# A change to a kernel

A Trainium2 kernel in raw Bass. Each change is traced through the code before it is run; then its result is given, and at the end why.

## The inputs

From the reference program:

~~~python
D_MODEL = 1024
BATCH = 1
SEQ = 512
DEPTH = 1
CHUNK = 64
MIX_WIDTH = D_MODEL
LRU_WIDTH = MIX_WIDTH // 2
ATT_WIDTH = MIX_WIDTH - LRU_WIDTH
LRU_BLOCKS = 8
LRU_BLOCK_W = LRU_WIDTH // LRU_BLOCKS
CONV_W = 4
LRU_C = 8.0
ATT_HEADS = 8
ATT_HEAD_DIM = ATT_WIDTH // ATT_HEADS
Q_BLOCK = 128
D_FF = -(-8 * D_MODEL // (3 * 256)) * 256
IN_COLS = 2 * LRU_WIDTH + 3 * ATT_WIDTH
EPS = 1e-6
GRID_W = 64
HEAD_DIM = 64
NA_HEADS = 8
NA_KH_MAX = 8
NA_KW = 16
NA_QBLK = 16
NA_BAND = 2 * NA_KW
NA_W = NA_HEADS * HEAD_DIM
GQA_HEADS = 8
GQA_KV_HEADS = 2
GQA_QBLK = 128
ROPE_THETA = 10000.0
GQA_Q_W = GQA_HEADS * HEAD_DIM
GQA_KV_W = GQA_KV_HEADS * HEAD_DIM
MEM_TOKENS = 256
MEM_HEADS = 4
MEM_HEAD_DIM = 128
MEM_W = MEM_HEADS * MEM_HEAD_DIM
N_BRANCH = 3
BRANCH_WIDTH = 512
GATE_W = N_BRANCH * D_MODEL
IN_W = 3 * NA_W + GQA_Q_W + 2 * GQA_KV_W + MEM_W + GATE_W
N_EXPERTS = 16
EC_CAPACITY_FACTOR = 2
D_FF_EXPERT = 1024
LN_EPS = 1e-5
RMS_EPS = 1e-6
NEG_INF = -1e30
def setup_inputs(seed=0):
    out = dict(first_inputs(seed))
    for name, value in second_inputs(seed + 1).items():
        if name != "x":
            out[name + "_2"] = value
    return out
def setup_inputs(seed=0):
    import zlib
    import numpy as np
    out = dict(_drawn_inputs(seed))
    spreads = {}
    factors = {'b_rg': 8.0,
     'b_ig': 8.0,
     'b_gate_2': 8.0,
     'na_rpb_2': 28.167,
     'gqa_q_gain_2': 8.0,
     'gqa_k_gain_2': 8.0,
     'ln2_b_2': 2.751}
    for name, (base, spread) in spreads.items():
        noise = np.random.default_rng([zlib.crc32(name.encode()), seed]).standard_normal(out[name].shape)
        drawn = base * np.exp(spread * noise) if base else spread * noise
        out[name] = __import__('jax').numpy.asarray(drawn.astype(out[name].dtype))
    for name, factor in factors.items():
        out[name] = (out[name] * factor).astype(out[name].dtype)
    return out
~~~

## The kernel

This version passes the check below. Parts that the changes do not touch are left out, as marked.

~~~python
from contextlib import ExitStack
import numpy as np
import concourse.bass as bass
from concourse import mybir
P = 128
S = 512
D = 1024
KT = D // P
TT = S // P
UC = 256
DFF = 2816
E = 16
CAP = 64
DFE = 1024
M = 256
QE = 4
RS = 8
ALPHA = 2.0 ** 0.25
NEG = -1e30
F32 = mybir.dt.float32
F32R = mybir.dt.float32r
U32 = mybir.dt.uint32
ALU = mybir.AluOpType
ACT = mybir.ActivationFunctionType
AX = mybir.AxisListType.X
C_ID, C_LT, C_NEG, C_NAM, C_ONE, C_TC = 0, 128, 256, 384, 480, 608
C_EPS6, C_EPS5, C_COS, C_SIN, C_IOTA = 612, 613, 614, 742, 870
C_N1 = C_IOTA
C_N = C_IOTA + S
V_GMIX, V_GFFN, V_CW, V_CB, V_BRG, V_BIG, V_LAM, V_GLRU, V_GATT, V_BG, V_GQ = 0, 8, 16, 32, 36, 40, 44, 48, 52, 56, 80
V_N = 80 + 128
class Step:
    def __init__(self, kind, counts, after=None, kw=None, dst=None, src=None,
                 u=None, w=None, c0=0, K=KT, mode=None, evac=None, nt=S, row0=0, who=(), r0=0,
                 dh=None, dl=None, nf=0, T=TT, scale=None, perm=False, f32=False, const=1.0, n0=0,
                 d=0, grow=None, rows=None,
                 att=None, h=0, half=0, n=0, qt=(), nkt=(), a=None):
        self.kind, self.counts, self.after, self.kw, self.dst, self.src = kind, counts, after, kw, dst, src
        self.u, self.w, self.c0, self.K, self.mode, self.evac = u, w, c0, K, mode, evac
        self.nt, self.row0, self.who, self.r0 = nt, row0, who, r0
        self.dh, self.dl, self.nf, self.T, self.scale = dh, dl, nf, T, scale
        self.perm, self.f32, self.const, self.n0 = perm, f32, const, n0
        self.d, self.grow, self.rows = d, grow, rows
        self.att, self.h, self.half, self.n, self.qt, self.nkt, self.a = att, h, half, n, qt, nkt, a
        self.c = self.o = None
def number(plan):
    at = {}
    for st in plan:
        st.at = dict(at)
        for s, n in st.counts.items():
            at[s] = at.get(s, 0) + n
        st.end = dict(at)
    return at
def build(nc, x, w_in, w_out, w_ffn_in, w_ffn_out, mem, w_in2, w_memkv, w_branch, w_out2, w_router,
# ... lines 55 to 57 left out
    def at(name, kb, shape, dt=F32):
        return nc.alloc_sbuf_tensor_at(name, shape, dt, offset=base + int(kb * 1024), align_bytes=32)
    def sem(name):
        return ctx.enter_context(nc.semaphore(name))
    XH = at("XH", 0, [P, KT, S], F32R)
    XL = at("XL", 16, [P, KT, S], F32R)
    YSQ = at("YSQ", 24, [P, 4, S])
    X2T = at("X2T", 0, [P, KT, S])
    WH = at("WH", 32, [P, 2, KT * UC], F32R)
    WL = at("WL", 48, [P, 2, KT * UC], F32R)
    AH = at("AH", 64, [P, KT, S], F32R)
    AL = at("AL", 80, [P, KT, S], F32R)
    XN = at("XN", 64, [P, TT, D])
    MH = at("MH", 144.5, [P, KT, M], F32R)
    ML = at("ML", 152.5, [P, KT, M], F32R)
    LX = at("LX", 64, [P, 4, 3 + S])
    LTH = at("LTH", 64, [P, 4, S])
    LG = at("LG", 72.25, [P, 4, S])
    LC = at("LC", 80.5, [P, 4, S])
    LI = at("LI", 88.5, [P, 4, S])
    YL_ = at("YL_", 80.5, [P, 4, S])
    SE = at("SE", 64, [P, 2, 2, S])
    SP_ = at("SP_", 72, [P, 2, S])
    SC = at("SC", 92, [P, 2, S])
    RBC = at("RBC", 78, [P, S])
    YH2 = at("YH2", 64, [P, 4, S], F32R)
    YL2 = at("YL2", 80, [P, 4, S], F32R)
    SN = at("SN", 64, [P, 2, 2, M])
    TMP = at("TMP", 189.5, [P, 4, S])
    VN = at("VN", 72, [P, TT, 512])
    GQT = at("GQT", 88, [P, TT, 512])
    R0 = 96.5
    LR = at("LR", R0 + 40, [P, 4, S])
    MEMT = at("MEMT", R0 + 40, [P, 2, D])
    RAW = at("RAW", R0, [P, 2, KT * UC])
    RING = at("RING", R0, [P, RS, 2048])
    QT = at("QT", R0 + 16, [P, 4, S])
    KTT = at("KTT", R0 + 24, [P, 4, S])
    VT = at("VT", R0 + 32, [P, TT, 512])
    YT = at("YT", R0 + 40, [P, TT, 512])
    FG = at("FG", R0 + 16, [P, 2, S])
    FP = at("FP", R0 + 20, [P, 2, S])
    VB = at("VB", R0 + 32, [P, 4, 2, 512])
    QG = at("QG", R0 + 16, [P, 4, S])
    KG = at("KG", R0 + 24, [P, 2, S])
    QM = at("QM", R0 + 32, [P, 4, S])
    RT = at("RT", R0 + 24, [P, 3, 640])
    GFIN = at("GFIN", R0 + 16, [P, D])
    LNR = at("LNR", 64, [P, 2, D])
    GT = at("GT", R0 + 44, [P, 2, S])
    MG = at("MG", R0 + 48, [P, KT, S])
    KD = at("KD", R0 + 40, [P, TT, 256])
    X = at("X", 160.5, [P, TT, D])
    B48 = at("B48", 160.5, [P, 8, 8, 48])
    CST = at("CST", 176.5, [P, C_N1])
    VEC = at("VEC", 180, [P, V_N])
    ST = at("ST", 181, [P, 128])
    MKT = at("MKT", 181.5, [P, 4, M])
    MV = at("MV", 185.5, [P, 2, 512])
    PB = at("PB", 189.5, [P, 2, 2, S])
    PT = at("PT", 197.5, [P, 4, 256])
    KVT = at("KVT", 201.5, [P, TT, 256])
    BD = at("BD", 201.5, [P, 2, 4, P])
    YN = at("YN", 72, [P, TT, 512])
    IDB = at("IDB", 0, [P, E * CAP])
    OHT = at("OHT", 4, [P, TT, QE * CAP], F32R)
    XS = at("XS", 8, [P, KT, QE, CAP])
    SS = at("SS", 24, [P, 2, S], F32R)
    HT = at("HT", 28, [P, 2, KT, CAP])
    GUS = at("GUS", 36, [CAP, 4 * 512])
    LOH = at("LOH", 44, [CAP, 4 * 512])
    SG = at("SG", 52, [CAP, DFE])
    YHM = at("YHM", 56, [P, 2, D], F32R)
    YLM = at("YLM", 197.5, [P, 2, D], F32R)
    IOTA = at("IOTA", 205.5, [P, S])
    GCOL = at("GCOL", 180.8125, [P, E])
    ICOL = at("ICOL", 180.875, [P, E])
    LN2R = at("LN2R", 0, [P, 2, D])
    AF = at("AF", 56, [E, S])
    VAL = at("VAL", 58, [E, 2 * CAP])
    IDX = at("IDX", 58.5, [E, 2 * CAP])
    IDU = at("IDU", 59, [E, CAP], U32)
    WR = at("WR", 60, [P, KT, E])
    LGT = at("LGT", 61, [P, TT, E])
    X2H = at("X2H", 64, [P, TT, D], F32R)
    X2L = at("X2L", 80, [P, TT, D], F32R)
    ps = [ctx.enter_context(nc.psum_tensor(f"bank{i}", [P, 512], F32)) for i in range(8)]
    LIN, SB, TR, PV = ps[0:3], ps[3:5], ps[5:7], ps[7]
    TXB = [TR[0], TR[1], SB[0], SB[1]]
    ident = CST[:, C_ID:C_ID + P]
    ones = CST[:, C_ONE:C_ONE + P]
    def vec(c, n=1):
        return VEC[:, c:c + n]
# ... lines 151 to 157 left out
    consts_in, mem_in, rows_in, b48_in, xre_in, out_in, bd_in, bd0, moe_in = (
        sem(n) for n in "consts_in mem_in rows_in b48_in xre_in out_in bd_in bd0 moe_in".split())
    xd = nc.dram_tensor("x_saved", (S, D), F32, kind="Internal").ap().rearrange("(t p) d -> p t d", p=P)
    win_rpb = nc.dram_tensor("win_rpb", (16, 120, 48), F32, kind="Internal").ap()
# ... lines 162 to 164 left out
    def wait(e, name, values, less=0):
        v = values.get(name, 0) - less
        if v > 0:
            e.wait_ge(s[name], v)
    plan = []
    units, results, txs = [], [], []
    narrow = []
    lin_of, prev_of = [], []
    def add(kind, counts, **kw):
        st = Step(kind, counts, **kw)
        plan.append(st)
        return st
    def unit(w, c0, K, mode, evac, dst=None, src="x", nt=S, row0=0, **kw):
        nres = 2 if mode == "F" else nt // 256
        sh = []
        for r in range(nres):
            if evac == "ffn":
                sh.append("act" if r == 0 else "dve")
            elif evac in ("accX", "mixX", "branch"):
                sh.append("dve")
            elif evac in ("gate", "naq", "scaled"):
                sh.append("act")
            else:
                sh.append("act" if (r + len(units)) % 2 else "dve")
        counts = dict(w_hi=1, w_lo=1, res=nres, evA=sh.count("act"), evD=sh.count("dve"))
        if evac == "ffn":
            counts.update(act_hi=1, act_lo=1)
        st = add("unit", counts, u=len(units), w=w, c0=c0, K=K, mode=mode, evac=evac, dst=dst, src=src,
                 nt=nt, row0=row0, who=sh, r0=len(results), kw=kw)
        units.append(st)
        for r in range(nres):
            b = (len(results) if not lin_of else lin_of[-1] + 1) % (2 if narrow else 3)
            prev_of.append(max((i for i, c in enumerate(lin_of) if c == b), default=None))
            lin_of.append(b)
            results.append((st, r))
        return st
    def tx(src, dh, dl, nf, T, scale=None, perm=False, f32=False, const=1.0, **kw):
        st = add("tx", dict(tx_ps=nf, tx_hi=nf, tx_lo=0 if f32 else nf), src=src, dh=dh, dl=dl, nf=nf,
                 T=T, scale=scale, perm=perm, f32=f32, const=const, n0=len(txs), kw=kw)
        txs.extend([st] * nf)
        return st
    def rms(src, dst, d, grow=None, **kw):
        return add("rms", dict(sd=1, rc=1, nrm=TT), src=src, dst=dst, d=d, grow=grow, kw=kw)
    atts = []
    def attention(kind, heads, halves, fill, after):
        n = heads * halves
        mine = []
        per = len(fill) / n
        done = 0
        narrow.append(True)
        def s_step(i):
            h, half = divmod(i, halves)
            a = add("S", dict(qk=2), att=kind, h=h, half=half, n=len(atts), after=after, r0=len(results))
            a.counts.update(dict(e_ab=2) if kind == "stick" else dict(mx=2))
            a.qt = [2 * half, 2 * half + 1]
            a.nkt = [q + 1 for q in a.qt] if kind == "stick" else [4, 4] if kind == "gqa" else [2, 2]
            mine.append(a)
            atts.append(a)
        def w_step(i):
            add("W", dict(st_d=2), a=mine[i])
        def x_step(i):
            add("X", dict(p=2), a=mine[i])
        def t_step(i):
            add("T", dict(tr=1), a=mine[i])
        def c_step(i):
            mine[i].c = add("C", dict(ptA=1, ptD=int(mine[i].nkt[1] > 2)), a=mine[i])
        def o_step(i):
            mine[i].o = add("O", dict(pv=1, o=1), a=mine[i])
        turn = (((x_step, 2), (s_step, 0), (o_step, 3), (t_step, 2), (c_step, 2), (w_step, 0)) if kind == "stick" else
                ((c_step, 2), (s_step, 0), (o_step, 2), (x_step, 1), (t_step, 1)))
        for i in range(n + max(lag for _, lag in turn)):
            for f, lag in turn:
                if 0 <= i - lag < n:
                    f(i - lag)
            while done < len(fill) and done < per * (i + 1):
                fill[done]()
                done += 1
        narrow.clear()
        return mine[-1].o
    win, win2 = w_in[0], w_in2[0]
    rms(X, XN, D, ready=x_in)
    tx(XN, XH, XL, KT, TT, scale=V_GMIX, feeds="x")
# ... lines 247 to 270 left out
    last = attention("stick", 8, 2, fill, qkv)
    rms(YT, YT, 512, after=last)
    tx(YT, XH[:, 4:8], XL[:, 4:8], 4, TT, scale=V_GATT, k0=4, feeds="x")
    for j in range(4):
        unit(w_out[0], UC * j, KT, "T", "accX")
    rms(X, XN, D, after=plan[-1])
    tx(XN, XH, XL, KT, TT, scale=V_GFFN, feeds="x")
    for f0, nf in ((0, 8), (8, 8), (16, 6)):
        for f in range(f0, f0 + nf):
            unit(w_ffn_in[0], P * f, KT, "F", "ffn", f=f - f0)
        for j in range(4):
            unit(w_ffn_out[0], UC * j, nf, "T", "accX", src="a", row0=P * f0)
    fin = rms(X, X, D, grow=GFIN, after=plan[-1])
    save = add("save", dict(saved=16))
    txx = tx(X, XH, XL, KT, TT, norm=fin)
    for j in range(2):
        unit(win2, UC * j, KT, "F", "naq", dst=lambda r, j=j: QT[:, 2 * j + r, :])
    for j in range(2):
        unit(win2, 512 + UC * j, KT, "F", "copy", dst=lambda r, j=j: KTT[:, 2 * j + r, :])
# ... lines 290 to 301 left out
    def gate(g, j):
        return lambda: unit(win2, 2816 + D * g + UC * j, KT, "F", "gate", g=g, j=j)
    def branch(g, j):
        return lambda: unit(w_branch[0, g], UC * j, 4, "F", "branch", src="y", g=g, j=j)
# ... lines 306 to 314 left out
    tx(GQT, QG, None, 4, TT, f32=True, const=0.125)
    tx(KD, KG, None, 2, TT, f32=True)
# ... lines 317 to 326 left out
        gate(2, j)()
        branch(2, j)()
    add("msplit", dict(ms_hi=KT, ms_lo=KT), after=plan[-1])
    for j in range(4):
        unit(w_out2[0], UC * j, KT, "T", "mixX")
    last_mix = plan[-1]
    ln1 = add("ln", dict(ms=1, sd=1, rc=1, nrm=TT), rows=LNR, after=plan[-1])
    tx2 = tx(X, X2T, None, KT, TT, f32=True, norm=ln1)
    router = add("router", dict(lgp=1, xal=TT))
    total = number(plan)
    res_shares = []
    a = d = 0
    for st, r in results:
# ... lines 340 to 344 left out
    for st in txs:
# ... lines 346 to 348 left out
    SRC = {"x": (XH, XL), "m": (MH, ML), "a": (AH, AL), "y": (YH2, YL2)}
    def bank_free(e, st, n):
        if prev_of[n] is not None:
            evacuated(e, prev_of[n])
        if lin_of[n]:
            wait(e, "st_d", st.at)
        if lin_of[n] == 2:
            wait(e, "mx", st.at)
            wait(e, "p", st.at)
    class Chain:
        def __init__(self, e, name):
            self.e, self.s, self.n = e, sem(name), 0
        def link(self, ins):
            ins.then_inc(self.s, 1)
            self.n += 1
            self.e.wait_ge(self.s, self.n)
        def sign(self, ins):
            ins.then_inc(self.s, 1)
            self.n += 1
            return self.n
        def need(self, value):
            self.e.wait_ge(self.s, value)
    def pieces(a, b):
        bank = TR[b][:, :].rearrange("p (k q) -> p k q", k=2)
        if a.nkt[0] >= 2 * b + 2:
            return [(PT[:, 2 * b:2 * b + 2, :], bank)]
        return [(PT[:, 2 * b, :], bank[:, 0, :]), (PT[:, 2 * b + 1, P:], bank[:, 1, P:])]
# ... lines 376 to 382 left out
    def score_bank(a, j):
        return ps[score_banks[2 * a.n + j]]
    def evacuated(e, n):
        a, d = res_shares[n]
        if a:
            e.wait_ge(s["evA"], a)
        if d:
            e.wait_ge(s["evD"], d)
    def score_bank_free(e, a, j):
        for n in range(a.r0 - 1, -1, -1):
# ... lines 393 to 403 left out
    def shaped(st, bank):
        if st.mode == "F":
            return bank[:, :st.nt]
        return bank[:, :].rearrange("p (t c) -> p t c", t=2)
    def rope_views():
        return (RT[:, 0, :].rearrange("p (h c) -> p h c", h=10),
                RT[:, 1, :].rearrange("p (i h c) -> p i h c", i=2, h=10),
                RT[:, 2, :].rearrange("p (i h c) -> p i h c", i=2, h=10))
    def rotate(engine, link, t, two, i, factors, op):
        xn = rope_views()[0]
        for n, col in enumerate(factors):
            f = CST[:, col + 32 * t:col + 32 * t + 32].unsqueeze(1).to_broadcast([P, 10, 32])
            ins = engine.tensor_tensor(two[:, n], xn[:, :, n::2], f, ALU.mult)
        link(ins)
        q = GQT[:, t, :].rearrange("p (h c) -> p h c", h=8)
        engine.tensor_tensor(q[:, :, i::2], two[:, 0, 0:8], two[:, 1, 0:8], op)
        for dup in range(2):
            kd = KD[:, t, :].rearrange("p (g u c) -> p g u c", g=2, u=2)[:, :, dup, i::2]
            ins = engine.tensor_tensor(kd, two[:, 0, 8:10], two[:, 1, 8:10], op)
        return ins
    def tokens_first(st, f, bank, dst):
        t, g = divmod(f, 2)
        return bank.rearrange("p (f c) -> p f c", c=P), dst[:, 4 * g:4 * g + 4, t * P:t * P + P]
    def layer_norm_act(act, end):
        wait(act, "ms", end)
        nc.scalar.activation(ST[:, 4:8], ST[:, 97:105:2], ACT.Sqrt,
                             bias=CST[:, C_EPS5:C_EPS5 + 1]).then_inc(s["sd"], 1)
    def layer_norm_stats(link, tiles):
        V = nc.vector
        for t in tiles:
            V.bn_stats(ST[:, 48 + 12 * t:54 + 12 * t], X[:, t, 0:512])
            link(V.bn_stats(ST[:, 54 + 12 * t:60 + 12 * t], X[:, t, 512:1024]))
    def layer_norm_dve(dve, link, end, rows_, landed, value, tiles=range(TT)):
        V = nc.vector
        layer_norm_stats(link, tiles)
        for t in range(TT):
            ins = V.bn_aggr(ST[:, 96 + 2 * t:98 + 2 * t],
                            ST[:, 48 + 12 * t:60 + 12 * t].rearrange("p (i c) -> p i c", i=2))
        ins.then_inc(s["ms"], 1)
        wait(dve, "sd", end)
        V.reciprocal(ST[:, 8:12], ST[:, 4:8]).then_inc(s["rc"], 1)
        wait(dve, "rc", end)
        wait(dve, "ms", end)
        dve.wait_ge(landed, value)
        for t in range(TT):
            link(V.scalar_tensor_tensor(X[:, t, :], X[:, t, :], ST[:, 96 + 2 * t:97 + 2 * t],
                                        rows_[:, 0, :], ALU.subtract, ALU.mult))
            V.scalar_tensor_tensor(X[:, t, :], X[:, t, :], ST[:, 8 + t:9 + t],
                                   rows_[:, 1, :], ALU.mult, ALU.add).then_inc(s["nrm"], 1)
    QUADS, CH = E // QE, 24
# ... lines 454 to 456 left out
    GU = [LIN[0], LIN[1], LIN[2], PV]
    XG = [SB[0], SB[1], GU[2], GU[3]]
    YB = [SB, TR]
    HB = TR[0]
    gu_v = w_gu[0].rearrange("e (k p) f -> p (e k) f", p=P)
    dn_v = w_down[0].rearrange("e (i k p) d -> p (e i) k d", k=2, p=P)
    def quads(e, body):
        body(0, True, False)
        with e.Fori(1, QUADS - 1) as p:
            body(p, False, False)
        body(QUADS - 1, False, True)
# ... lines 468 to 492 left out
    def experts_pool(pool):
        pool.wait_ge(gth, 4 * QUADS)
        for i in range(2):
            pool.dma_start(LN2R[:, i, :], rows[3 + i].partition_broadcast(P)).then_inc(rows2_in, 16)
    def experts_act(act, chain):
        A = nc.scalar.activation
# ... lines 499 to 506 left out
        def outputs(x, e):
            for h in range(2):
                A(YHM[:, e, 512 * h:512 * h + 512], YB[e][h][:, :], ACT.Copy,
                  scale=GCOL[:, bass.ds(x, 1)]).then_inc(yh, 1)
        def body(p, first, last):
            for n in range(2 * CH):
# ... lines 513 to 544 left out
    def experts_dve(dve, chain):
        V, link = nc.vector, chain.link
# ... lines 547 to 574 left out
        def outputs(x, e):
            for h in range(2):
                dve.wait_ge(yh, 2 * x + h + 1)
                c = slice(512 * h, 512 * h + 512)
                V.scalar_tensor_tensor(YLM[:, e, c], YB[e][h][:, :], GCOL[:, bass.ds(x, 1)],
                                       YHM[:, e, c].bitcast(F32), ALU.mult, ALU.subtract).then_inc(yl, 1)
        def one_hot_tokens(p):
            for t in range(TT):
                ins = V.tensor_scalar(OHT[:, t, :], IDB[:, bass.ds(p * QE * CAP, QE * CAP)],
                                      CST[:, C_TC + t:C_TC + t + 1], None, ALU.is_equal)
            ins.then_inc(oht, 1)
        def accumulate(g, k):
            dve.wait_ge(sct, 8 * g + k + 1)
            xs = X[:, k // 2, 512 * (k % 2):512 * (k % 2) + 512]
            V.tensor_tensor(xs, TR[k % 2][:, :], xs, ALU.add).then_inc(acc, 1)
        def body(p, first, last):
            for n in range(2 * CH):
# ... lines 592 to 626 left out
    def affinities(t):
        nc.tensor.wait_ge(s["tx_hi"], tx2.at["tx_hi"] + 2 * t + 2)
        for k in range(KT):
            ins = nc.tensor.matmul(PV[:, E * t:E * t + E], X2T[:, k, t * P:t * P + P], WR[:, k, :],
                                   start=k == 0, stop=k == KT - 1)
        if t == TT - 1:
            ins.then_inc(s["lgp"], 1)
    def experts_pe(pe):
        T = nc.tensor
# ... lines 636 to 651 left out
        def gather(p):
            pe.wait_ge(oht, p + 1)
            for d in range(KT):
                o = XG[d // 2][:, d % 2 * 256:d % 2 * 256 + 256]
                for t in range(TT):
                    T.matmul(o, X2H[:, t, d * P:d * P + P], OHT[:, t, :], start=t == 0, stop=False)
                    ins = T.matmul(o, X2L[:, t, d * P:d * P + P], OHT[:, t, :], start=False, stop=t == TT - 1)
                if d % 2:
                    ins.then_inc(gth, 1)
        def scatter(g, k, experts):
            t, c = slice(k // 2 * P, k // 2 * P + P), slice(512 * (k % 2), 512 * (k % 2) + 512)
            if k == 0:
                pe.wait_ge(yh, 2 * experts)
                pe.wait_ge(yl, 2 * experts)
                pe.wait_ge(ssr, g + 1)
            if k >= 2:
                pe.wait_ge(acc, 8 * g + k - 1)
            for e in range(2):
                T.matmul(TR[k % 2][:, :], SS[:, e, t], YHM[:, e, c], start=e == 0, stop=False)
                ins = T.matmul(TR[k % 2][:, :], SS[:, e, t], YLM[:, e, c], start=False, stop=e == 1)
            ins.then_inc(sct, 1)
# ... lines 673 to 728 left out
    def _(sp):
        for t in range(TT):
            sp.dma_start(X[:, t, :], xv[t]).then_inc(x_in[t], 16)
        for st in plan:
            if st.kind == "unit":
                u, K = st.u, st.K
                if u >= 2:
                    sp.wait_ge(s["w_lo"], u - 1)
                dst = RAW[:, u % 2, :K * UC].rearrange("p (k c) -> p k c", c=UC)
                if st.evac == "ffn":
                    for g in range(2):
                        src = st.w[:, g * DFF + st.c0:g * DFF + st.c0 + P].rearrange("(k p) c -> p k c", p=P)
                        sp.dma_start(dst[:, :, g * P:g * P + P], src).then_inc(raw_in[u % 2], 16)
                else:
                    src = st.w[st.row0:st.row0 + K * P, st.c0:st.c0 + UC].rearrange("(k p) c -> p k c", p=P)
                    for h in range(2):
                        kk = slice(h * K // 2, (h + 1) * K // 2)
                        sp.dma_start(dst[:, kk, :], src[:, kk, :]).then_inc(raw_in[u % 2], 16)
                if u == 1:
# ... lines 748 to 751 left out
    def _(pool):
# ... lines 753 to 761 left out
        for st in plan:
            if st is fin:
                wait(pool, "evD", st.at)
                pool.dma_start(GFIN[:, :], rows[0].partition_broadcast(P)).then_inc(rows_in, 16)
            elif st.kind == "save":
                wait(pool, "nrm", st.at)
# ... lines 768 to 776 left out
            elif st is ln1:
                wait(pool, "ms_lo", st.at)
                for i in range(2):
                    pool.dma_start(LNR[:, i, :], rows[1 + i].partition_broadcast(P)).then_inc(rows_in, 16)
            elif st is router:
                for t in range(TT):
# ... lines 783 to 791 left out
            elif st is txx:
                wait(pool, "saved", st.at)
                wait(pool, "tx_lo", st.end)
                pool.wait_ge(win_in, 16 * 16)
                for r in range(8):
                    src = bass.AP(win_rpb.tensor, (7 - r) * 48, [[120 * 48, 16], [15 * 48, 8], [1, 8 * 48]])
                    pool.dma_start(B48[r::8, :, :, :].rearrange("p h r j -> p h (r j)"), src).then_inc(b48_in, 16)
            elif st is band:
                wait(pool, "evA", st.at)
                wait(pool, "evD", st.at)
                for cb, bs in enumerate((0, 8, 24, 32)):
                    for b in range(2):
# ... lines 804 to 807 left out
    def _(act):
        chain = Chain(act, "act_chain")
        link = chain.link
        A = nc.scalar.activation
# ... lines 812 to 815 left out
        def split_hi(u):
            if u >= len(units):
                return
            n = units[u].K * UC
            act.wait_ge(raw_in[u % 2], 32 * (u // 2 + 1))
            if u >= 2:
                act.wait_ge(s["res"], units[u - 1].r0)
            A(WH[:, u % 2, :n], RAW[:, u % 2, :n], ACT.Copy).then_inc(s["w_hi"], 1)
        def evacuate(st):
            for r, who in enumerate(st.who):
                n = st.r0 + r
                bank = LIN[lin_of[n]]
                if st.evac == "ffn" and r == 1:
                    act.wait_ge(s["evD"], res_shares[n][1])
                    f = st.kw["f"]
                    A(AH[:, f, :], FP[:, f % 2, :], ACT.Copy).then_inc(s["act_hi"], 1)
# ... lines 832 to 836 left out
                elif st.evac == "gate":
                    wait(act, "evD", st.at)
                    ins = A(GT[:, r, :], bank[:, :], ACT.Sigmoid,
                            bias=vec(V_BG + 8 * st.kw["g"] + 2 * st.kw["j"] + r))
# ... lines 841 to 865 left out
        def exponentials(a):
# ... lines 867 to 871 left out
            for j in range(2):
                nk = a.nkt[j] * P
                if a.att == "stick":
                    act.wait_ge(s["st_d"], 2 * n + j + 1)
                    A(PB[:, n % 2, j, :nk], SE[:, n % 2, j, :nk], ACT.Exp).then_inc(s["p"], 1)
                else:
                    act.wait_ge(s["mx"], a.at.get("mx", 0) + j + 1)
# ... lines 879 to 882 left out
        for st in plan:
# ... lines 884 to 887 left out
            elif k == "tx":
                for f in range(st.nf):
                    act.wait_ge(s["tx_ps"], st.n0 + f + 1)
                    src, dst = TXB[(st.n0 + f) % 4][:, :st.T * P], st.dh[:, f, :]
                    if "norm" in st.kw:
# ... lines 893 to 896 left out
                    scale = st.const if st.scale is None else vec(st.scale + f)
                    A(dst, src, ACT.Copy, scale=scale).then_inc(s["tx_hi"], 1)
            elif k == "rms":
                for t in range(TT):
                    if "ready" in st.kw:
                        act.wait_ge(st.kw["ready"][t], 16)
                    elif st.src is YT:
                        wait(act, "o", st.at)
                    else:
                        wait(act, "evD", st.at, int(t < 2))
                    if st.dst is YT:
                        dump = PB[:, t // 2, t % 2, :]
                    else:
                        dump = XN[:, t, :] if t >= 2 or "ready" in st.kw else PB[:, t, :, :].rearrange("p a b -> p (a b)")
                    ins = A(dump, st.src[:, t, :], ACT.Square, accum_out=ST[:, t:t + 1])
                link(ins)
                A(ST[:, 4:8], ST[:, 0:4], ACT.Sqrt, scale=1.0 / st.d, bias=eps6).then_inc(s["sd"], 1)
                if "ready" in st.kw:
                    split_hi(0)
            elif k == "ln":
# ... lines 917 to 940 left out
            elif k == "lsquare":
                act.wait_ge(s["lrec"], 1)
                wait(act, "res", st.after.end)
                A(YSQ[:, :, :], YL_[:, :, :], ACT.Square).then_inc(s["ysq"], 1)
            elif k == "lnorm":
                act.wait_ge(s["ysum"], 1)
                A(RBC[:, :], LIN[0][:, :], ACT.Sqrt, scale=1.0 / 512, bias=eps6).then_inc(s["ysd"], 1)
                act.preload_act_table_set("natural_log_exp_and_others")
            elif k == "lsplit":
                act.wait_ge(s["yn"], 1)
                for c in range(4):
                    A(XH[:, c, :], YL_[:, c, :], ACT.Copy, scale=vec(V_GLRU + c)).then_inc(s["yhi"], 1)
            elif k == "rope":
                act.wait_ge(s["rms_q"], st.half + 1)
# ... lines 955 to 968 left out
            elif k == "msplit":
                wait(act, "evD", st.at)
                wait(act, "res", st.at)
                for f in range(KT):
# ... lines 973 to 975 left out
    def _(dve):
        chain = Chain(dve, "dve_chain")
        link = chain.link
        V = nc.vector
        dve.wait_ge(consts_in, 32)
        def split_lo(u):
            if u >= len(units):
                return
            n = units[u].K * UC
            dve.wait_ge(s["w_hi"], u + 1)
            V.tensor_tensor(WL[:, u % 2, :n], RAW[:, u % 2, :n], WH[:, u % 2, :n].bitcast(F32),
                            ALU.subtract).then_inc(s["w_lo"], 1)
        def evacuate(st):
            for r, who in enumerate(st.who):
                if who != "dve":
                    continue
                n = st.r0 + r
                bank = LIN[lin_of[n]]
                dve.wait_ge(s["res"], n + 1)
                if st.evac in ("accX", "mixX"):
                    xs = X[:, 2 * r:2 * r + 2, st.c0:st.c0 + UC]
                if st.evac == "ffn":
                    f = st.kw["f"]
                    dve.wait_ge(s["evA"], res_shares[n][0])
                    V.tensor_tensor(FP[:, f % 2, :], bank[:, :], FG[:, f % 2, :], ALU.mult).then_inc(s["evD"], 1)
                    dve.wait_ge(s["evD"], res_shares[n][1])
                    dve.wait_ge(s["act_hi"], st.end["act_hi"])
                    V.tensor_tensor(AL[:, f, :], FP[:, f % 2, :], AH[:, f, :].bitcast(F32),
                                    ALU.subtract).then_inc(s["act_lo"], 1)
                elif st.evac == "accX":
                    V.tensor_tensor(xs, shaped(st, bank), xs, ALU.add).then_inc(s["evD"], 1)
                elif st.evac == "mixX":
                    dve.wait_ge(xre_in, 16)
                    V.scalar_tensor_tensor(xs, xs, ALPHA, shaped(st, bank), ALU.mult, ALU.add).then_inc(s["evD"], 1)
                    if st is last_mix and r == 0:
                        dve.wait_ge(s["evD"], res_shares[n][1])
                        layer_norm_stats(link, (0, 1))
                elif st.evac == "branch":
                    dve.wait_ge(s["evA"], st.at["evA"])
                    m, g = MG[:, 2 * st.kw["j"] + r, :], GT[:, r, :]
                    if st.kw["g"] == 0:
                        V.tensor_tensor(m, bank[:, :], g, ALU.mult).then_inc(s["evD"], 1)
                    else:
                        link(V.tensor_tensor(g, bank[:, :], g, ALU.mult))
                        V.tensor_tensor(m, m, g, ALU.add).then_inc(s["evD"], 1)
                else:
                    V.tensor_copy(st.dst(r), shaped(st, bank)).then_inc(s["evD"], 1)
        def weights(a):
            n, v = a.n, [0, 0]
# ... lines 1025 to 1091 left out
        def rope(st):
            H = 10
# ... lines 1094 to 1116 left out
        for st in plan:
# ... lines 1118 to 1121 left out
            elif k == "tx" and not st.f32:
                for f in range(st.nf):
                    dve.wait_ge(s["tx_hi"], tx_free[st.n0 + f][0])
                    src, hi, lo = TXB[(st.n0 + f) % 4][:, :st.T * P], st.dh[:, f, :].bitcast(F32), st.dl[:, f, :]
                    if "norm" in st.kw:
# ... lines 1127 to 1138 left out
            elif k == "rms":
                wait(dve, "sd", st.end)
                V.reciprocal(ST[:, 8:12], ST[:, 4:8]).then_inc(s["rc"], 1)
                wait(dve, "rc", st.end)
                if st.grow is not None:
                    dve.wait_ge(rows_in, 16)
                for t in range(TT):
                    r = ST[:, 8 + t:9 + t]
# ... lines 1147 to 1151 left out
                    ins.then_inc(s["nrm"], 1)
                if "ready" in st.kw:
                    split_lo(0)
            elif k == "ln":
                wait(dve, "evD", st.at)
                layer_norm_dve(dve, link, st.end, st.rows, rows_in, 48, tiles=(2, 3))
            elif k == "conv":
                wait(dve, "evA", st.after.end)
                wait(dve, "evD", st.after.end)
                link(V.memset(LX[:, :, 0:3], 0.0))
                for c in range(4):
# ... lines 1163 to 1222 left out
    def _(pe):
        T = nc.tensor
        pe.wait_ge(consts_in, 32)
        def product(st):
            XHs, XLs = SRC[st.src]
            wh, wl = (w[:, st.u % 2, :st.K * UC].rearrange("p (k c) -> p k c", c=UC) for w in (WH, WL))
            pe.wait_ge(s["w_lo"], st.u + 1)
            if st.src == "a":
                wait(pe, "act_lo", st.at)
            wait(pe, "ylo", st.at)
            i0 = plan.index(st)
            fresh = plan[i0 - 1] if i0 else None
            if fresh is not None and fresh.kind == "msplit":
                step_by = (s["ms_lo"], fresh.at.get("ms_lo", 0) + 1, 0)
            elif fresh is not None and fresh.kind == "tx" and fresh.kw.get("feeds") == st.src:
                step_by = (s["tx_lo"], fresh.at.get("tx_lo", 0) + 1, fresh.kw.get("k0", 0))
            else:
                step_by = None
            if step_by is None:
                wait(pe, "tx_lo", st.at)
                wait(pe, "ms_lo", st.at)
            else:
                wait(pe, "tx_lo", fresh.at)
                wait(pe, "ms_lo", fresh.at)
            waited = set()
            def tile_there(k):
                if step_by and k not in waited and k >= step_by[2]:
                    waited.add(k)
                    pe.wait_ge(step_by[0], step_by[1] + k - step_by[2])
            for r in range(len(st.who)):
                n = st.r0 + r
                bank = LIN[lin_of[n]]
                bank_free(pe, st, n)
                if st.mode == "F":
                    c = slice(P * r, P * r + P)
                    for k in range(st.K):
                        tile_there(k)
                        hi, lo = XHs[:, k, :st.nt], XLs[:, k, :st.nt]
                        T.matmul(bank[:, :st.nt], wh[:, k, c], hi, start=k == 0, stop=False)
                        T.matmul(bank[:, :st.nt], wh[:, k, c], lo, start=False, stop=False)
                        ins = T.matmul(bank[:, :st.nt], wl[:, k, c], hi, start=False, stop=k == st.K - 1)
                else:
                    for i in range(2):
                        t = slice((2 * r + i) * P, (2 * r + i + 1) * P)
                        o = bank[:, i * UC:i * UC + UC]
                        for k in range(st.K):
                            tile_there(k)
                            T.matmul(o, XHs[:, k, t], wh[:, k, :], start=k == 0, stop=False)
                            T.matmul(o, XHs[:, k, t], wl[:, k, :], start=False, stop=False)
                            ins = T.matmul(o, XLs[:, k, t], wh[:, k, :], start=False, stop=k == st.K - 1)
                ins.then_inc(s["res"], 1)
        def banks_idle(st):
            for name in ("ptA", "ptD", "tx_hi", "tx_lo", "sig"):
                wait(pe, name, st.at)
        def qk(a, j):
            b = (a.h % 2) * 64
            h2 = a.h // 2
            qc = slice(a.qt[j] * P, a.qt[j] * P + P)
            if a.att == "stick":
                return QT[b:b + 64, h2, qc], KTT[b:b + 64, h2, 0:a.nkt[j] * P]
            if a.att == "na":
                bs = (0, 8, 24, 32)[a.qt[j]]
                return QT[b:b + 64, h2, qc], KTT[b:b + 64, h2, :].rearrange("p (r c) -> p r c", r=8)[:, :, bs:bs + 32]
            if a.att == "gqa":
                return QG[b:b + 64, h2, qc], KG[b:b + 64, a.h // 4, :]
            return QM[:, a.h, qc], MKT[:, a.h, :]
        later = []
        def scores(a, j):
            q, kk = qk(a, j)
            o = score_bank(a, j)[:, 0:a.nkt[j] * P]
            if a.att == "na":
                o = o.rearrange("p (r c) -> p r c", r=8)
            score_bank_free(pe, a, j)
            T.matmul(o, q, kk, start=True, stop=True).then_inc(s["qk"], 1)
        def flush():
            while later:
                scores(later.pop(), 1)
        def values(a, j, kt):
            if a.att == "stick":
                return VT[:, kt, 64 * a.h:64 * a.h + 64]
            if a.att == "na":
                return VB[:, a.qt[j], kt, 64 * a.h:64 * a.h + 64]
            if a.att == "gqa":
                return KVT[:, kt, 128 + 64 * (a.h // 4):192 + 64 * (a.h // 4)]
            return MV[:, kt, P * a.h:P * a.h + P]
        for st in plan:
# ... lines 1309 to 1312 left out
            elif k == "tx":
# ... lines 1314 to 1323 left out
                for f in range(st.nf):
                    n = st.n0 + f
                    if f >= 4:
                        hi, lo = tx_free[n - 4]
                        pe.wait_ge(s["tx_hi"], hi)
                        if lo:
                            pe.wait_ge(s["tx_lo"], lo)
                    if "norm" in st.kw:
                        t, g = divmod(f, 2)
# ... lines 1333 to 1360 left out
            elif k == "S":
                wait(pe, "evA", st.after.end)
                wait(pe, "evD", st.after.end)
                wait(pe, "band", st.after.end)
                wait(pe, "tx_hi", st.after.end)
                for name in ("sig", "tx_hi", "tx_lo"):
                    wait(pe, name, st.at)
# ... lines 1368 to 1381 left out
            elif k == "O":
                a = st.a
                wait(pe, "ptA", a.c.end)
                wait(pe, "ptD", a.c.end)
                wait(pe, "o", st.at)
                dv = P if a.att == "mem" else 64
# ... lines 1388 to 1412 left out
    for at, f in ((C_COS, np.cos), (C_SIN, np.sin)):
# ... lines 1414 to 1416 left out
def kernel(**inputs):
    import concourse.bacc as _bacc
    from concourse.bass_utils import run_bass_kernel_spmd as _run
    a = {k: np.ascontiguousarray(v) for k, v in inputs.items()}
    def cols(v):
        return v.reshape(-1, P).T
    conv = a["conv_w"][0].reshape(4, 4, P).transpose(2, 1, 0).reshape(P, 16)
    vecs = np.concatenate(
        [cols(a["norm_mix"]), cols(a["norm_ffn"]), conv, cols(a["conv_b"]), cols(a["b_rg"]), cols(a["b_ig"]),
         cols(a["lru_lambda"]), cols(a["norm_lru_out"]), cols(a["norm_att_out"]), cols(a["b_gate_2"]),
         np.tile(a["gqa_q_gain_2"], (P, 1)), np.tile(a["gqa_k_gain_2"], (P, 1))], axis=1)
    rows = np.concatenate([a["norm_final"][None], a["ln1_g_2"], a["ln1_b_2"], a["ln2_g_2"], a["ln2_b_2"]])
# ... lines 1429 to 1432 left out
        w_out2=a["w_out_2"], w_router=a["w_router_2"], w_gu=a["w_gate_up_2"], w_down=a["w_down_2"],
# ... lines 1434 to 1436 left out
    args = {k: nc.dram_tensor(k, v.shape, F32, kind="ExternalInput").ap() for k, v in arrays.items()}
    args["out"] = nc.dram_tensor("out", (1, S, D), F32, kind="ExternalOutput").ap()
# ... lines 1439 to 1441 left out
~~~

## The check

Each version is built for the chip and then run in the instruction-level simulator with its race detector on. The run must end, and the outputs must be finite and agree with the reference within bounds. A version can fail by a data race, a semaphore race, a deadlock, NaN or inf, wrong values, a read of memory that it has not written, or a refusal by the build. The simulator fills memory that was never written with NaN and refuses most reads of bytes that still belong to an earlier tile.

## Change 1, to the kernel above

~~~diff
--- before.py
+++ after.py
@@ -32,7 +32,7 @@
 class Step:
     def __init__(self, kind, counts, after=None, kw=None, dst=None, src=None,
                  u=None, w=None, c0=0, K=KT, mode=None, evac=None, nt=S, row0=0, who=(), r0=0,
-                 dh=None, dl=None, nf=0, T=TT, scale=None, perm=False, f32=False, const=1.0, n0=0,
+                 dh=None, dl=None, nf=0, T=TT, k0=0, cols=UC, scale=None, perm=False, f32=False, const=1.0, n0=0,
                  d=0, grow=None, rows=None,
                  att=None, h=0, half=0, n=0, qt=(), nkt=(), a=None):
         self.kind, self.counts, self.after, self.kw, self.dst, self.src = kind, counts, after, kw, dst, src
@@ -41,6 +41,7 @@
         self.dh, self.dl, self.nf, self.T, self.scale = dh, dl, nf, T, scale
         self.perm, self.f32, self.const, self.n0 = perm, f32, const, n0
         self.d, self.grow, self.rows = d, grow, rows
+        self.k0, self.cols = k0, cols
         self.att, self.h, self.half, self.n, self.qt, self.nkt, self.a = att, h, half, n, qt, nkt, a
         self.c = self.o = None
 def number(plan):
@@ -174,8 +175,8 @@
         st = Step(kind, counts, **kw)
         plan.append(st)
         return st
-    def unit(w, c0, K, mode, evac, dst=None, src="x", nt=S, row0=0, **kw):
-        nres = 2 if mode == "F" else nt // 256
+    def unit(w, c0, K, mode, evac, dst=None, src="x", nt=S, row0=0, k0=0, **kw):
+        nres = {"F": 2, "T": nt // 256, "wide": TT}[mode]
         sh = []
         for r in range(nres):
             if evac == "ffn":
@@ -190,7 +191,7 @@
         if evac == "ffn":
             counts.update(act_hi=1, act_lo=1)
         st = add("unit", counts, u=len(units), w=w, c0=c0, K=K, mode=mode, evac=evac, dst=dst, src=src,
-                 nt=nt, row0=row0, who=sh, r0=len(results), kw=kw)
+                 nt=nt, row0=row0, who=sh, r0=len(results), k0=k0, cols=512 if mode == "wide" else UC, kw=kw)
         units.append(st)
         for r in range(nres):
             b = (len(results) if not lin_of else lin_of[-1] + 1) % (2 if narrow else 3)
@@ -271,15 +272,17 @@
     last = attention("stick", 8, 2, fill, qkv)
     rms(YT, YT, 512, after=last)
     tx(YT, XH[:, 4:8], XL[:, 4:8], 4, TT, scale=V_GATT, k0=4, feeds="x")
-    for j in range(4):
-        unit(w_out[0], UC * j, KT, "T", "accX")
+    for k0 in (0, 4):
+        for j in range(2):
+            unit(w_out[0], 512 * j, 4, "wide", "accX", k0=k0, row0=P * k0)
     rms(X, XN, D, after=plan[-1])
     tx(XN, XH, XL, KT, TT, scale=V_GFFN, feeds="x")
     for f0, nf in ((0, 8), (8, 8), (16, 6)):
         for f in range(f0, f0 + nf):
             unit(w_ffn_in[0], P * f, KT, "F", "ffn", f=f - f0)
-        for j in range(4):
-            unit(w_ffn_out[0], UC * j, nf, "T", "accX", src="a", row0=P * f0)
+        for k0 in (0, 4):
+            for j in range(2):
+                unit(w_ffn_out[0], 512 * j, min(4, nf - k0), "wide", "accX", src="a", k0=k0, row0=P * (f0 + k0))
     fin = rms(X, X, D, grow=GFIN, after=plan[-1])
     save = add("save", dict(saved=16))
     txx = tx(X, XH, XL, KT, TT, norm=fin)
@@ -327,8 +330,9 @@
         gate(2, j)()
         branch(2, j)()
     add("msplit", dict(ms_hi=KT, ms_lo=KT), after=plan[-1])
-    for j in range(4):
-        unit(w_out2[0], UC * j, KT, "T", "mixX")
+    for k0 in (0, 4):
+        for j in range(2):
+            unit(w_out2[0], 512 * j, 4, "wide", "accX" if k0 else "mixX", k0=k0, row0=P * k0)
     last_mix = plan[-1]
     ln1 = add("ln", dict(ms=1, sd=1, rc=1, nrm=TT), rows=LNR, after=plan[-1])
     tx2 = tx(X, X2T, None, KT, TT, f32=True, norm=ln1)
@@ -404,6 +408,8 @@
     def shaped(st, bank):
         if st.mode == "F":
             return bank[:, :st.nt]
+        if st.mode == "wide":
+            return bank[:, :]
         return bank[:, :].rearrange("p (t c) -> p t c", t=2)
     def rope_views():
         return (RT[:, 0, :].rearrange("p (h c) -> p h c", h=10),
@@ -734,13 +740,13 @@
                 u, K = st.u, st.K
                 if u >= 2:
                     sp.wait_ge(s["w_lo"], u - 1)
-                dst = RAW[:, u % 2, :K * UC].rearrange("p (k c) -> p k c", c=UC)
+                dst = RAW[:, u % 2, :K * st.cols].rearrange("p (k c) -> p k c", c=st.cols)
                 if st.evac == "ffn":
                     for g in range(2):
                         src = st.w[:, g * DFF + st.c0:g * DFF + st.c0 + P].rearrange("(k p) c -> p k c", p=P)
                         sp.dma_start(dst[:, :, g * P:g * P + P], src).then_inc(raw_in[u % 2], 16)
                 else:
-                    src = st.w[st.row0:st.row0 + K * P, st.c0:st.c0 + UC].rearrange("(k p) c -> p k c", p=P)
+                    src = st.w[st.row0:st.row0 + K * P, st.c0:st.c0 + st.cols].rearrange("(k p) c -> p k c", p=P)
                     for h in range(2):
                         kk = slice(h * K // 2, (h + 1) * K // 2)
                         sp.dma_start(dst[:, kk, :], src[:, kk, :]).then_inc(raw_in[u % 2], 16)
@@ -816,7 +822,7 @@
         def split_hi(u):
             if u >= len(units):
                 return
-            n = units[u].K * UC
+            n = units[u].K * units[u].cols
             act.wait_ge(raw_in[u % 2], 32 * (u // 2 + 1))
             if u >= 2:
                 act.wait_ge(s["res"], units[u - 1].r0)
@@ -903,7 +909,7 @@
                     elif st.src is YT:
                         wait(act, "o", st.at)
                     else:
-                        wait(act, "evD", st.at, int(t < 2))
+                        wait(act, "evD", st.at, TT - 1 - t)
                     if st.dst is YT:
                         dump = PB[:, t // 2, t % 2, :]
                     else:
@@ -981,7 +987,7 @@
         def split_lo(u):
             if u >= len(units):
                 return
-            n = units[u].K * UC
+            n = units[u].K * units[u].cols
             dve.wait_ge(s["w_hi"], u + 1)
             V.tensor_tensor(WL[:, u % 2, :n], RAW[:, u % 2, :n], WH[:, u % 2, :n].bitcast(F32),
                             ALU.subtract).then_inc(s["w_lo"], 1)
@@ -993,7 +999,7 @@
                 bank = LIN[lin_of[n]]
                 dve.wait_ge(s["res"], n + 1)
                 if st.evac in ("accX", "mixX"):
-                    xs = X[:, 2 * r:2 * r + 2, st.c0:st.c0 + UC]
+                    xs = X[:, r, st.c0:st.c0 + st.cols]
                 if st.evac == "ffn":
                     f = st.kw["f"]
                     dve.wait_ge(s["evA"], res_shares[n][0])
@@ -1003,13 +1009,14 @@
                     V.tensor_tensor(AL[:, f, :], FP[:, f % 2, :], AH[:, f, :].bitcast(F32),
                                     ALU.subtract).then_inc(s["act_lo"], 1)
                 elif st.evac == "accX":
+                    dve.wait_ge(s["evD"], st.at["evD"])
                     V.tensor_tensor(xs, shaped(st, bank), xs, ALU.add).then_inc(s["evD"], 1)
+                    if st is last_mix:
+                        dve.wait_ge(s["evD"], res_shares[n][1])
+                        layer_norm_stats(link, (r,))
                 elif st.evac == "mixX":
                     dve.wait_ge(xre_in, 16)
                     V.scalar_tensor_tensor(xs, xs, ALPHA, shaped(st, bank), ALU.mult, ALU.add).then_inc(s["evD"], 1)
-                    if st is last_mix and r == 0:
-                        dve.wait_ge(s["evD"], res_shares[n][1])
-                        layer_norm_stats(link, (0, 1))
                 elif st.evac == "branch":
                     dve.wait_ge(s["evA"], st.at["evA"])
                     m, g = MG[:, 2 * st.kw["j"] + r, :], GT[:, r, :]
@@ -1154,7 +1161,7 @@
                     split_lo(0)
             elif k == "ln":
                 wait(dve, "evD", st.at)
-                layer_norm_dve(dve, link, st.end, st.rows, rows_in, 48, tiles=(2, 3))
+                layer_norm_dve(dve, link, st.end, st.rows, rows_in, 48, tiles=())
             elif k == "conv":
                 wait(dve, "evA", st.after.end)
                 wait(dve, "evD", st.after.end)
@@ -1225,7 +1232,7 @@
         pe.wait_ge(consts_in, 32)
         def product(st):
             XHs, XLs = SRC[st.src]
-            wh, wl = (w[:, st.u % 2, :st.K * UC].rearrange("p (k c) -> p k c", c=UC) for w in (WH, WL))
+            wh, wl = (w[:, st.u % 2, :st.K * st.cols].rearrange("p (k c) -> p k c", c=st.cols) for w in (WH, WL))
             pe.wait_ge(s["w_lo"], st.u + 1)
             if st.src == "a":
                 wait(pe, "act_lo", st.at)
@@ -1261,6 +1268,14 @@
                         T.matmul(bank[:, :st.nt], wh[:, k, c], hi, start=k == 0, stop=False)
                         T.matmul(bank[:, :st.nt], wh[:, k, c], lo, start=False, stop=False)
                         ins = T.matmul(bank[:, :st.nt], wl[:, k, c], hi, start=False, stop=k == st.K - 1)
+                elif st.mode == "wide":
+                    t = slice(r * P, r * P + P)
+                    for k in range(st.K):
+                        tile_there(st.k0 + k)
+                        hi, lo = XHs[:, st.k0 + k, t], XLs[:, st.k0 + k, t]
+                        T.matmul(bank[:, :], hi, wh[:, k, :], start=k == 0, stop=False)
+                        T.matmul(bank[:, :], hi, wl[:, k, :], start=False, stop=False)
+                        ins = T.matmul(bank[:, :], lo, wh[:, k, :], start=False, stop=k == st.K - 1)
                 else:
                     for i in range(2):
                         t = slice((2 * r + i) * P, (2 * r + i + 1) * P)
~~~

### Trace

1. Hunks in order.
 - `Step`: gains `k0` and `cols`.
 - `unit`: gains `k0` and mode "wide", with `nres` = TT = 4 and `cols` = 512.
 - Plan: each of `w_out`, `w_ffn_out` and `w_out2` goes from four 256-column units over all K to two K-halves times two 512-column units. The second half of `w_out2` is "accX".
 - `shaped`: the whole bank for "wide".
 - SP loads, `split_hi`, `split_lo`, `product` views: RAW, WH and WL are viewed with `st.cols`.
 - ACT `rms`: the evD allowance goes from `int(t < 2)` to `TT - 1 - t`.
 - DVE `evacuate`: `xs` is one token tile by 512 columns. accX waits evD at `st.at`. LN stats are taken per `r` in the last unit.
 - `ln`: `tiles=()`.
 - PE: a wide branch.

2. Sizes. K * cols = 4 * 512 = 2048 = KT * UC, so a RAW, WH or WL slot is exactly filled. In the last FFN group (f0=16, nf=6), k0=0 gives K=4 and rows 2048 to 2560. k0=4 gives K = min(4, 2) = 2 and rows 2560 to 2816, which is DFF. The DMA halves for K=2 are k 0:1 and 1:2, two DMAs of 16 each, matching `32 * (u // 2 + 1)`. The space closes.

3. Are the wide matmuls legal? The output is `bank[:, :]`, 512 fp32, one 2 KiB bank. The Trainium skill (PSUM page) allows one bank per matmul output. The moving operand is 512 columns of F32R, as F mode already streams, and the stationary one is 128 columns. `start` at k==0 opens the only group in the bank. The last matmul, k = K-1, stops it. Legal.

4. Does PE read its inputs after they are written? The first `w_out` unit follows `tx(..., k0=4, feeds="x")`. It reads tiles 0 to 3, and `tile_there` waits only for k >= 4, so it takes no tx wait. Those tiles are the LRU half, covered by `wait(pe, "ylo", st.at)`. The next unit's predecessor is a unit, so `step_by` is None and `wait(pe, "tx_lo", st.at)` covers tiles 4 to 7. After msplit the first unit waits for tiles 0 to 3 one by one, and the second waits for all of `ms_lo`. FFN output units wait for `act_lo` at `st.at`. Covered.

5. Weight slots. `split_hi(u)` waits `res >= units[u-1].r0`, which is every result of unit u-2, whatever number it has. SP waits `w_lo >= u - 1` before refilling RAW. Four results per unit change nothing here.

6. PSUM rotation. Four results go round three banks, for instance 0, 1, 2, 0. `bank_free` waits on `prev_of[n]`, so r=3 waits for the evacuation of r=0. DVE evacuates r=0 after `res >= n + 1` without needing r=3, so there is no cycle.

7. Is X accumulated in order? The k0=4, j=0 unit rewrites `X[:, r, 0:512]`, last written by k0=0, j=0. `dve.wait_ge(s["evD"], st.at["evD"])` requires every evD increment of earlier steps, all issued earlier by DVE itself. No deadlock, and the read-after-write is fenced. mixX waits for xre_in, and accX then follows mixX by the same evD wait.

8. LN statistics. In `last_mix`, after each r, DVE waits for `res_shares[n][1]` and then reads both halves of `X[:, r]`. The left half came from the previous unit, inside `st.at`. Four tiles write ST 48 to 95, each ended by `link`. The `ln` step then adds none and aggregates all four. Complete.

9. The ACT `rms` wait, source side. The last unit's evD increments come in order r=0..3. For t=0 the value is st.at - 3, for t=2 it is st.at - 1, for t=3 it is st.at. Each says X tile t is finished in the right half, and the left half is older. Reading X is safe.

10. The same wait, destination side. `dump = XN[:, t, :] if t >= 2 or "ready" in st.kw else PB[...]`. The old wait for t >= 2 was the full evD, so the last result was complete, and with it all PE reads. Now t=2 waits for one less. What lies under `XN[:, 2, :]`? XN is at 64 KB, with 4 KB per tile, so tile 2 is 72 to 76 KB. AH is also at 64 KB, with 2 KB per k tile, so 72 to 76 KB is `AH[:, 4:6, :]`.

11. Who may still be reading there at `fin`? `fin = rms(X, X, D, grow=GFIN, after=plan[-1])` follows the last `w_ffn_out` unit: src "a", k0=4, K=2. Its r=3 pass has `t = slice(384, 512)` and reads `hi = XHs[:, st.k0 + k, t]`, so `AH[:, 4, 384:512]` and `AH[:, 5, 384:512]`. Both lie inside the dump of t=2, which writes all 1024 floats.

12. Does anything order them? ACT's dump for t=2 needs evD = st.at - 1, which is the evacuation of r=2. That needs `res` of r=2, not of r=3. PE issues r=3 at once, since its bank was freed by r=0. Could a `split_hi` on ACT in between wait for the final res? The call site in the plan loop is left out. Only `split_hi(0)` is primed in the first rms, so the visible pattern points to unit u preparing u+1, whose wait is `res >= units[u].r0`, the start of the last unit. That does not cover r=3. The accX evacuations belong to DVE, so ACT has no other visible wait there.

13. Can they overlap in time? A result takes 6 matmuls of 512 columns, at least about 1.3 us at one column per warm cycle. The r=2 evacuation, a one-element-per-cycle DVE add of 512, takes about 0.65 us. ACT does t=0 and t=1 at about 1 us each after r=0's evacuation, so t=2 can start near 3.3 us after r=0's result, while r=3 ends near 3.9 us. The Square dump writes `AH` while PE reads it. An overlap is likely, and no visible edge excludes it.

14. The other rms on this path, after `w_out`, dumps into XN while PE reads XH and XL at 0 to 32 KB. No overlap there. The t=0 and t=1 dumps go to PB, and t=3 waits for the full evD. So only `fin` at t=2 is exposed.

15. Weighing. Layout, weight slots, PSUM rotation, accumulation order and statistics all close. The finding is the relaxed rms wait, which also guarded the scratch destination: ACT writes `XN[:, 2, :]` over `AH[:, 4:6, :]` with nothing ordering it after the last r=3 matmuls. The forecast is that the race detector reports a data race between that ACT write and the PE read. The remaining doubt is the unprinted `split_hi` call site.

Verdict before the run: it fails with a data race (chance of passing: 8 in 100).

### Result

The version failed with a data race.

~~~text
RaceCondition: Single-core race (core 0)
WRITE(XN_57) without proper synchronization with prior op READ(AH_55) which is PE instruction #2648, but this WRITE is only synchronized with PE instructions through #2646.
Prior Instruction I-9313 :  PE Matmult out=[dt.float32@bank1_set:[[512, 128], [1, 512]]] in=[dt.float32r@WL_54_set+2048:[[4096, 128], [1, 512]], dt.float32r@AH_55_set+2432:[[4096, 128], [1, 128]]] start_tensor_calc=False stop_tensor_calc=False tile_size=(128, 128) tile_position=(0, 0) 
Current Instruction I-1963 : ACT Activation wait:S[evD]>=93 out=[dt.float32@XN_57_set+2048:[[4096, 128], [1, 1024]], dt.float32@ST_100_set+2:[[128, 128], [1, 1]]] in=[dt.float32@X_96_set+2048:[[4096, 128], [1, 1024]], 0, 1, 0] func=ActivationFunctionType.Square 
~~~

## Trying a fix

Step 12 found this fault: the Square at evD>=93 writes tile 2 (XN_57_set+2048) over AH_55_set+2432, k tile 4 of r=3. PE #2646 ends r=2; #2648 belongs to r=3. The repair must restore the full evD count for dumps into XN.

~~~diff
--- before.py
+++ after.py
@@ -910,5 +910,5 @@
                         wait(act, "o", st.at)
                     else:
-                        wait(act, "evD", st.at, TT - 1 - t)
+                        wait(act, "evD", st.at, TT - 1 - t if t < 2 else 0)
                     if st.dst is YT:
                         dump = PB[:, t // 2, t % 2, :]
~~~

For t=2 and t=3 the Square now waits for the evacuation of r=3, which follows that result's last matmul, so every AH read precedes the XN write. Tiles 0 and 1 keep the change's allowances and dump into PB. No count or space changes, and DVE's evacuations need nothing from this Square, so no cycle appears. The remaining risk is a later fault hidden by this one, for instance in the wide w_out2 units. Chance of passing: 88 in 100.

The patched version passed the check.

The pass confirms that the full count for t=2 closes the race (t=3 already had it), and the check met no second fault; the patched version was not run on a chip. The patch cures the fault and gives up the early start of t=2's Square. The `rms` after `w_out` pays the same wait, though step 14 found no overlap there. So the repair did not have to restore the full evD count for every dump into XN: in `fin`, a wait for the last unit's final `res` before t=2's Square would also order it after the AH reads (not run). Tiles 0 and 1 keep the change's allowances.

## Why change 1 failed

The rule is in the code: a write must be ordered after the earlier readers and writers of its destination, as well as after the writers of its source; here the evD wait gave both orders. Before the change, the allowance for t>=2 was 0, so the full evD count implied every `res`. The Trainium skill's architecture page calls unsynchronised access by independent engines a real hazard. A chip could feed PE squares instead of activations (not run).

The trace in hindsight. The forecast before the run was right. Steps 10 and 11 decided it, and both hold.

Step 4 is false in "so it takes no tx wait": with `step_by` set, the code still runs `wait(pe, "tx_lo", fresh.at)`, which covers earlier transposes. Its conclusion stands.

Step 12 rested on the left-out `split_hi` call site. The failing run settles that doubt, since no such wait had ordered ACT after the last pass. The times in step 13 are estimates, not run; F32R at one column per cycle is a guess.

To carry over. When a wait is relaxed tile by tile because each source tile is ready sooner, check what the instruction writes too: a scratch destination that aliases another engine's operand may have depended on the stricter count.
